# Strassen-Winograd weight sums by accumulating DMA, with a new sign convention, stage order and placement of the decay work

A Trainium2 kernel in Tile, reviewed for correctness before it was run.

## The reference

~~~python
import math
import jax, jax.numpy as jnp
from jax import lax
import numpy as np
D_MODEL = 1024
BATCH = 1
SEQ = 512
DEPTH = 1
PLE_DIM = 256
EPS = 1e-6
GLA_HEADS = 4
GLA_DK = D_MODEL // 2 // GLA_HEADS
GLA_DV = D_MODEL // GLA_HEADS
GLA_RANK = 16
GLA_TAU = 16.0
GLA_CHUNK = 64
GLA_QK_W = GLA_HEADS * GLA_DK
GLA_V_W = GLA_HEADS * GLA_DV
ATT_GROUPS = ((128, 1), (512, 4), (2048, 16))
ATT_HEADS_PER_GROUP = 4
ATT_HEAD_DIM = 128
N_ATT_GROUPS = len(ATT_GROUPS)
N_ATT_HEADS = N_ATT_GROUPS * ATT_HEADS_PER_GROUP
ATT_W = ATT_HEADS_PER_GROUP * ATT_HEAD_DIM
ATT_BLOCK = 128
REL_BUCKETS = 32
REL_MAX_DIST = 2048
D_FF = 4 * D_MODEL
NEG_INF = -1e30
SPLIT_SIZES = (GLA_QK_W, GLA_QK_W, GLA_V_W, GLA_V_W, GLA_RANK,
               N_ATT_GROUPS * 3 * ATT_W, 2 * D_MODEL)
IN_COLS = sum(SPLIT_SIZES)
kernel_name = "hybrid_gla_dilated_attn_gated_block"
def rmsnorm(x, g):
    xf = x.astype(jnp.float32)
    y = xf * lax.rsqrt(jnp.mean(xf * xf, axis=-1, keepdims=True) + EPS)
    return (y * g.astype(jnp.float32)).astype(x.dtype)
def _split_cols(h, sizes):
    offsets = np.cumsum(np.array(sizes))[:-1].tolist()
    return jnp.split(h, offsets, axis=-1)
def _t5_causal_bucket(n):
    max_exact = REL_BUCKETS // 2
    nf = np.maximum(n, 1).astype(np.float32)
    large = max_exact + (np.log(nf / max_exact) / np.log(REL_MAX_DIST / max_exact)
                         * (REL_BUCKETS - max_exact)).astype(np.int32)
    large = np.minimum(large, REL_BUCKETS - 1)
    return np.where(n < max_exact, n, large).astype(np.int32)
def _group_bias(rel_bias, g, dil):
    qi = np.arange(ATT_BLOCK)[:, None]
    kj = np.arange(2 * ATT_BLOCK)[None, :]
    dist = np.maximum(qi + ATT_BLOCK - kj, 0) * dil
    bucket = _t5_causal_bucket(dist)
    tab = rel_bias[:, g * ATT_HEADS_PER_GROUP:(g + 1) * ATT_HEADS_PER_GROUP]
    return jnp.transpose(tab[bucket], (2, 0, 1)).astype(jnp.float32)
def gla_mixer(q, k, v, log_a):
    B, S, H, dk = q.shape
    dv = v.shape[-1]
    C = GLA_CHUNK
    N = S // C
    def chunk(t):
        return t.astype(jnp.float32).reshape(B, N, C, H, t.shape[-1]).transpose(0, 3, 1, 2, 4)
    q, k, v, g = chunk(q), chunk(k), chunk(v), chunk(log_a)
    b = jnp.cumsum(g, axis=3)
    b_last = b[:, :, :, -1:, :]
    q_dec = q * (dk ** -0.5) * jnp.exp(b)
    k_in = k * jnp.exp(-b)
    k_out = k * jnp.exp(b_last - b)
    causal = np.tril(np.ones((C, C), dtype=bool))
    attn = jnp.where(causal, jnp.einsum('bhncd,bhnsd->bhncs', q_dec, k_in), 0.0)
    o_intra = jnp.einsum('bhncs,bhnsv->bhncv', attn, v)
    upd = jnp.einsum('bhncd,bhncv->nbhdv', k_out, v)
    decay = jnp.exp(b_last[:, :, :, 0, :]).transpose(2, 0, 1, 3)
    def step(state, inp):
        dec, u = inp
        return dec[..., None] * state + u, state
    _, states = lax.scan(step, jnp.zeros((B, H, dk, dv), jnp.float32), (decay, upd))
    o_inter = jnp.einsum('bhncd,nbhdv->bhncv', q_dec, states)
    return (o_intra + o_inter).transpose(0, 2, 3, 1, 4).reshape(B, S, H, dv)
def dilated_attention(q, k, v, bias, dil, win_steps):
    B, S, H, hd = q.shape
    BLK = ATT_BLOCK
    L = S // dil
    nb = -(-L // BLK)
    Lp = nb * BLK
    Z = B * dil
    def sub(t):
        return t.reshape(B, L, dil, H, hd).transpose(0, 2, 3, 1, 4).reshape(Z, H, L, hd)
    qs = jnp.pad(sub(q), ((0, 0), (0, 0), (0, Lp - L), (0, 0))).reshape(Z, H, nb, BLK, hd)
    def kv_blocks(t):
        t = jnp.pad(sub(t), ((0, 0), (0, 0), (BLK, Lp - L), (0, 0))).reshape(Z, H, nb + 1, BLK, hd)
        return jnp.concatenate([t[:, :, :-1], t[:, :, 1:]], axis=3)
    kb, vb = kv_blocks(k), kv_blocks(v)
    qi = np.arange(BLK)[:, None]
    kj = np.arange(2 * BLK)[None, :]
    delta = qi + BLK - kj
    band = (delta >= 0) & (delta <= win_steps)
    valid = band[None] & ((np.arange(nb)[:, None, None] > 0) | (kj >= BLK)[None])
    logits = jnp.einsum('zhnqd,zhnkd->zhnqk', qs, kb).astype(jnp.float32) * (hd ** -0.5)
    logits = jnp.where(valid, logits + bias[:, None], NEG_INF)
    m = jnp.max(logits, axis=-1, keepdims=True)
    pexp = jnp.exp(logits - m)
    s = jnp.sum(pexp, axis=-1, keepdims=True)
    o = jnp.einsum('zhnqk,zhnkd->zhnqd', pexp, vb.astype(jnp.float32)) / s
    lse = (m + jnp.log(s))[..., 0]
    o = o.reshape(B, dil, H, Lp, hd)[:, :, :, :L].transpose(0, 3, 1, 2, 4).reshape(B, S, H, hd)
    lse = lse.reshape(B, dil, H, Lp)[..., :L].transpose(0, 3, 1, 2).reshape(B, S, H)
    return o, lse
def setup_inputs(seed: int = 0) -> dict:
    key = jax.random.key(seed)
    ks = jax.random.split(key, 20)
    def nrm(k, shape, scale):
        return jax.random.normal(k, shape, jnp.float32) * scale
    return {
        "x": nrm(ks[0], (BATCH, SEQ, D_MODEL), 1.0),
        "p": nrm(ks[1], (DEPTH, BATCH, SEQ, PLE_DIM), 1.0),
        "ln1": 1.0 + nrm(ks[2], (DEPTH, D_MODEL), 0.02),
        "w_in": nrm(ks[3], (DEPTH, D_MODEL, IN_COLS), D_MODEL ** -0.5),
        "w_a2": nrm(ks[4], (DEPTH, GLA_RANK, GLA_QK_W), GLA_RANK ** -0.5),
        "b_a": nrm(ks[5], (DEPTH, GLA_QK_W), 0.1),
        "gla_gn": 1.0 + nrm(ks[6], (DEPTH, GLA_V_W), 0.02),
        "w_o_gla": nrm(ks[7], (DEPTH, GLA_V_W, D_MODEL), GLA_V_W ** -0.5),
        "w_o_attn": nrm(ks[8], (DEPTH, ATT_W, D_MODEL), ATT_W ** -0.5),
        "w_out": nrm(ks[9], (DEPTH, D_MODEL, D_MODEL), D_MODEL ** -0.5),
        "ln2": 1.0 + nrm(ks[10], (DEPTH, D_MODEL), 0.02),
        "w_mlp1": nrm(ks[11], (DEPTH, D_MODEL, D_FF), D_MODEL ** -0.5),
        "w_mlp2": nrm(ks[12], (DEPTH, D_FF, D_MODEL), D_FF ** -0.5),
        "ln3": 1.0 + nrm(ks[13], (DEPTH, D_MODEL), 0.02),
        "w_pp": nrm(ks[14], (DEPTH, PLE_DIM, D_MODEL), PLE_DIM ** -0.5),
        "w_pg": nrm(ks[15], (DEPTH, D_MODEL, D_MODEL), D_MODEL ** -0.5),
        "rel_bias": nrm(ks[16], (REL_BUCKETS, N_ATT_HEADS), 0.5),
        "ln_f": 1.0 + nrm(ks[17], (D_MODEL,), 0.02),
    }
def reference(x, p, ln1, w_in, w_a2, b_a, gla_gn, w_o_gla, w_o_attn, w_out,
              ln2, w_mlp1, w_mlp2, ln3, w_pp, w_pg, rel_bias, ln_f):
    B, S, _ = x.shape
    for i in range(DEPTH):
        h = rmsnorm(x, ln1[i])
        hq, hk, hv, hr, ha, hatt, hgate = _split_cols(h @ w_in[i], SPLIT_SIZES)
        log_a = jax.nn.log_sigmoid((ha @ w_a2[i] + b_a[i]).astype(jnp.float32)) / GLA_TAU
        o = gla_mixer(hq.reshape(B, S, GLA_HEADS, GLA_DK),
                      hk.reshape(B, S, GLA_HEADS, GLA_DK),
                      hv.reshape(B, S, GLA_HEADS, GLA_DV),
                      log_a.reshape(B, S, GLA_HEADS, GLA_DK))
        o = o * lax.rsqrt(jnp.mean(o * o, axis=-1, keepdims=True) + EPS)
        o = o.reshape(B, S, GLA_V_W) * gla_gn[i].astype(jnp.float32) * jax.nn.silu(hr.astype(jnp.float32))
        y_gla = o.astype(x.dtype) @ w_o_gla[i]
        hatt = hatt.reshape(B, S, N_ATT_GROUPS, 3, ATT_HEADS_PER_GROUP, ATT_HEAD_DIM)
        outs, lses = [], []
        for g, (win, dil) in enumerate(ATT_GROUPS):
            o_g, lse_g = dilated_attention(hatt[:, :, g, 0], hatt[:, :, g, 1], hatt[:, :, g, 2],
                                           _group_bias(rel_bias, g, dil), dil, win // dil)
            outs.append(o_g)
            lses.append(lse_g)
        wts = jax.nn.softmax(jnp.stack(lses, axis=0), axis=0)
        o_att = jnp.sum(wts[..., None] * jnp.stack(outs, axis=0), axis=0).reshape(B, S, ATT_W)
        y_att = o_att.astype(x.dtype) @ w_o_attn[i]
        g_gla, g_att = jnp.split(hgate, 2, axis=-1)
        mix = (jax.nn.sigmoid(g_gla) * y_gla + jax.nn.sigmoid(g_att) * y_att) @ w_out[i]
        x = x + mix
        h2 = rmsnorm(x, ln2[i])
        x = x + jnp.square(jax.nn.relu(h2 @ w_mlp1[i])) @ w_mlp2[i]
        h3 = rmsnorm(x, ln3[i])
        x = x + jax.nn.sigmoid(h3 @ w_pg[i]) * (p[i] @ w_pp[i])
    return rmsnorm(x, ln_f)
_drawn_inputs = setup_inputs
def setup_inputs(seed=0):
    import zlib
    import numpy as np
    out = dict(_drawn_inputs(seed))
    spreads = {}
    factors = {'ln1': 4.029,
     'b_a': 3.896,
     'gla_gn': 8.0,
     'ln2': 12.282,
     'ln3': 200.0,
     'ln_f': 23.689,
     'rel_bias': 2.988,
     'p': 8.0,
     'w_pp': 8.0,
     'w_pg': 8.0}
    for name, (base, spread) in spreads.items():
        noise = np.random.default_rng([zlib.crc32(name.encode()), seed]).standard_normal(out[name].shape)
        drawn = base * np.exp(spread * noise) if base else spread * noise
        out[name] = __import__('jax').numpy.asarray(drawn.astype(out[name].dtype))
    for name, factor in factors.items():
        out[name] = (out[name] * factor).astype(out[name].dtype)
    return out
~~~

## The kernel before

This version passed the check below.

Parts that the change does not touch are left out, as marked.

~~~python
import math
from contextlib import ExitStack
import numpy as np
import concourse.bass as bass
import concourse.tile as tile
from concourse import mybir
from concourse._compat import with_exitstack
F32 = mybir.dt.float32
F32R = mybir.dt.float32r
I32 = mybir.dt.int32
AF = mybir.ActivationFunctionType
OP = mybir.AluOpType
AX = mybir.AxisListType
PSUM = bass.MemoryType.PSUM
DRAM = bass.MemoryType.DRAM
P = 128
T = 512
D = 1024
KC = D // P
EPS = 1e-6
NEG = -1e30
HD_SCALE = 128 ** -0.5
NS = 3
GQ, GK, GV, GR, GHA, ATT, GATE = 0, 512, 1024, 2048, 3072, 3088, 7696
def att_col(g, which):
    return ATT + (g * 3 + which) * 512
QUADS = ("quad", "quadt")
def weight_units():
# ... lines 29 to 37 left out
    def quad(name, src, col, kind="quad"):
        for m, k in ((0, 0), (1, 0), (1, 1), (0, 1)):
            u.append((f"{name}.A{m + 1}{k + 1}", kind, src, k, col + m * (P if kind == "quad" else 256)))
    fm("k0", "w_in", att_col(0, 1), 4)
    fm("q1", "w_in", att_col(1, 0), 4)
# ... lines 43 to 65 left out
        for kk in range(16):
            u.append((f"m2s{sub}.{kk}", "tm", "w_mlp2", kk * 2 * P, sub * 512))
    for j in range(2):
        u.append((f"pp{j}.0", "tm", "w_pp", 0, j * 512))
    for j in range(2):
        tm(f"pg{j}", "w_pg", j * 512)
    return u
UNITS = weight_units()
UNIT = {u[0]: i for i, u in enumerate(UNITS)}
STAGES = (("A11", "B11", "a"), ("S1", "T1", "c"), ("S2", "T2", "a"), ("A22", "T4", "d"), ("S3", "T3", "a"),
          ("A12", "B21", "b"), ("S4", "B22", "c"))
BEGIN = {0: (((0, 0), "a"),), 1: (((1, 1), "c"),), 2: (((0, 1), "a"),), 3: (((1, 0), "d"),)}
END = {4: (((1, 1), "a"), ((1, 0), "a")), 5: (((0, 0), "b"),), 6: (((0, 1), "c"),)}
def operand_order():
    names = []
    for name, kind, *_ in UNITS:
        if kind not in QUADS:
            names.append(name)
        elif name.endswith("A11"):
            names += [f"{name[:-3]}{a}" for a, _, _ in STAGES]
    return names
OPERANDS = operand_order()
OPERAND = {n: i for i, n in enumerate(OPERANDS)}
C_LN2, C_LN3, C_BA, C_GN, C_LN1, C_LO, C_N = 0, 8, 16, 20, 28, 36, 38
W0, W12 = 384, 256
NU, NW, PIECE, WAYS = 69, 5, 8, 2
NRAW = 6
NWARM = 8
@with_exitstack
def block_kernel(ctx, tc, xT, ws, pT, wts, wha, wa2, vec, lnf, rel, onehot, ident_d, mask_d, out):
    nc = tc.nc
    V, S, TE, SY, GP = nc.vector, nc.scalar, nc.tensor, nc.sync, nc.gpsimd
    const = ctx.enter_context(tc.tile_pool(name="const", bufs=1))
    wst = ctx.enter_context(tc.tile_pool(name="wst", bufs=NRAW))
    wsp = ctx.enter_context(tc.tile_pool(name="wsp", bufs=1))
    st = ctx.enter_context(tc.tile_pool(name="st", bufs=2))
    ar = ctx.enter_context(tc.tile_pool(name="ar", bufs=NU))
    mm = ctx.enter_context(tc.tile_pool(name="mm", bufs=4, space=PSUM))
    sm = ctx.enter_context(tc.tile_pool(name="sm", bufs=4, space=PSUM))
    dr = ctx.enter_context(tc.tile_pool(name="dr", bufs=1, space=DRAM))
    ctx.enter_context(tc.manual_schedule())
    def u32(name="u"):
        return ar.tile([P, T], F32, tag="u", name=name)
    def u32r(name="ur"):
        return ar.tile([P, T], F32R, tag="u", name=name)
    def mmt():
        return mm.tile([P, T], F32, tag="mm", name="mmt")
    def smt():
        return sm.tile([P, T], F32, tag="sm", name="smt")
    side, later = [], []
    def step():
        if later:
            later.pop(0)()
        if side:
            g = side.pop(0)
            if next(g, "end") != "end":
                side.insert(min(WAYS - 1, len(side)), g)
    def drain():
        while side or later:
            step()
    ready, raw = {}, {}
    done = [-3]
    def load(name):
        w = wst.tile([P, 1024], F32, tag="w", name="w")
        SY.dma_start(w, wts[UNIT[name]])
        return w
    def prepare(i):
        name = OPERANDS[i]
        if name in UNIT and UNITS[UNIT[name]][1] not in QUADS:
            raw[name] = load(name)
            return
        q, what = name.rsplit(".", 1)
        def t(x):
            return raw[f"{q}.{x}"]
        if what == "A11":
            for x in ("A11", "A21", "A22"):
                raw[f"{q}.{x}"] = load(f"{q}.{x}")
        elif what == "S1":
            w = raw[name] = wst.tile([P, 1024], F32, tag="w", name="w")
            V.tensor_tensor(w, t("A21"), t("A22"), op=OP.add)
        elif what == "S2":
            V.tensor_tensor(t("A21"), t("A11"), t("A21"), op=OP.subtract)
            raw[f"{q}.S3"] = t("A21")
            V.tensor_tensor(t("A11"), t("S1"), t("A11"), op=OP.subtract)
            raw[name] = t("A11")
        elif what == "A22":
            raw[f"{q}.A12"] = load(f"{q}.A12")
        elif what == "S4":
            V.tensor_tensor(t("S2"), t("A12"), t("S2"), op=OP.subtract)
            raw[name] = t("S2")
    def fetch(upto):
        while done[0] < min(upto, len(OPERANDS) - 1):
            i = done[0] = done[0] + 1
            if i >= 0:
                w, hi = ready[OPERANDS[i]]
                lo = wsp.tile([P, 1024], F32R, tag="lo", name="lo", bufs=NW - 1)
                V.tensor_tensor(lo, w, hi.bitcast(F32), op=OP.subtract)
                ready[OPERANDS[i]] = (hi, lo)
            if 0 <= i + 1 < len(OPERANDS):
                w = raw[OPERANDS[i + 1]]
                hi = wsp.tile([P, 1024], F32R, tag="hi", name="hi", bufs=NW)
                S.activation(hi, w, AF.Copy)
                ready[OPERANDS[i + 1]] = (w, hi)
            if 0 <= i + 2 < len(OPERANDS):
                prepare(i + 2)
    def weight(name, ahead=NW - 3):
        fetch(OPERAND[name] + ahead)
        return ready[name]
    def run(mms, n=PIECE, shared=False):
        for i in range(0, len(mms), n):
            for o, l, r, a, b in mms[i:i + n]:
                TE.matmul(o, lhsT=l, rhs=r, start=a, stop=b, skip_group_check=shared)
            step()
    def three(ps, pairs):
        res, n = [], len(pairs)
        for i, ((lh, ll), (rh, rl)) in enumerate(pairs):
            res += [(ps, lh, rh, i == 0, False), (ps, lh, rl, False, False), (ps, ll, rh, False, i == n - 1)]
# ... lines 183 to 185 left out
    def fm(name, rhs, off=0, w=None, ps=None):
        w = w or weight(name)
        ps = ps or mmt()
        run(three(ps, [(cols(w, slice(off + i * P, off + (i + 1) * P)), rhs[i]) for i in range(len(rhs))]))
        return ps
    def tmaj(name, lhs, evac, cls=False, tts=range(4)):
        n = len(lhs) // 2
        for i in range(n):
            weight(f"{name}.{i}", 0)
        for tt in tts:
            tok = slice(tt, T, 4) if cls else slice(tt * P, (tt + 1) * P)
            ps = mmt()
            mms = three(ps, [(cols(lhs[k], tok), cols(ready[f"{name}.{k // 2}"], slice((k % 2) * 512, (k % 2 + 1) * 512)))
                             for k in range(len(lhs))])
            if tt < 3:
                run(mms)
            else:
                for i in range(n):
                    run(mms[6 * i:6 * i + 6])
                    fetch(OPERAND[f"{name}.{n - 1}"] + i + 1 + (NW - 2 - n if n < 4 else 0))
            evac(tt, ps)
    HT = T // 2
    def halves(t):
        return slice(t * HT, (t + 1) * HT)
    def strassen(name, xo, finish, tm=False, scale=1.0, extra=None):
        bank, sums = {}, {}
        def stage(op, xname, b):
            wh, wl = weight(f"{name}.{op}")
            fresh = b not in bank
            if fresh:
                bank[b] = mmt()
            mms = []
            for pr in range(4):
                xh, xl = xo(xname, pr)
                for n in range(2):
                    o = bank[b][:, halves(n)]
                    if tm:
                        c, r = slice(n * P, (n + 1) * P), slice(pr * 256, (pr + 1) * 256)
                        three = ((xh[:, c], wh[:, r]), (xl[:, c], wh[:, r]), (xh[:, c], wl[:, r]))
                    else:
                        c = slice((2 * pr + n) * P, (2 * pr + n + 1) * P)
                        three = ((wh[:, c], xh), (wh[:, c], xl), (wl[:, c], xh))
                    for i, (l, r) in enumerate(three):
                        mms.append((o, l, r, fresh and not mms, pr == 3 and i == 2))
            run(mms, shared=True)
        def begin(c, b):
            def go():
                sums[c] = u32()
                S.activation(sums[c], bank[b], AF.Copy, scale=scale)
            later.insert(0, go)
        def end(c, b):
            later.append(lambda: finish(*c, sums[c], bank[b]))
        for i, s in enumerate(STAGES):
            stage(*s)
            for c, b in BEGIN.get(i, ()):
                begin(c, b)
            for c, b in END.get(i, ()):
                end(c, b)
            if extra:
                extra(i)
    def add(s, ps, scale=None):
        if scale is None:
            V.tensor_tensor(s, s, ps, op=OP.add)
        else:
            V.scalar_tensor_tensor(out=s, in0=ps, scalar=scale, in1=s, op0=OP.mult, op1=OP.add)
    def split_hi(x, col=None):
        hi = u32r()
        if col is None:
            S.activation(hi, x, AF.Copy)
        else:
            S.activation(hi, x, AF.Copy, scale=col)
        return hi
    def split_lo(x, hi, col=None):
        lo = u32r()
        if col is None:
            V.tensor_tensor(lo, x, hi.bitcast(F32), op=OP.subtract)
        else:
            V.scalar_tensor_tensor(out=lo, in0=x, scalar=col, in1=hi.bitcast(F32), op0=OP.mult, op1=OP.subtract)
        return hi, lo
    def split(x, col=None):
        return split_lo(x, split_hi(x, col), col)
    def split_later(x, res, j):
        def first():
            hi = split_hi(x)
            later.append(lambda: res.__setitem__(j, split_lo(x, hi)))
        later.append(first)
    def rsqrt(r, ms, n):
        v = st.tile([P, n], F32, tag=f"rv{n}", name="rv", bufs=4)
        V.tensor_scalar(v, ms, EPS, None, op0=OP.add)
        GP.tensor_tensor(r, v, mh[:, 0:n], op=OP.pow)
    def square(x):
        t = u32()
        S.activation(t, x, AF.Square, scale=1.0 / 32.0)
        return t
    def rms_tok(acc):
# ... lines 281 to 283 left out
        r = const.tile([P, 4], F32, name="rtok", bufs=3)
        rsqrt(r, ps[:, 0:4], 4)
        return r
    def rms_gen(acc, res, wait=0, gap=0):
# ... lines 288 to 301 left out
        bc = const.tile([P, T], F32, tag="rstd", name="rstd", bufs=2)
        S.activation(bc, pb, AF.Copy)
        res += [r, bc, pb]
    assert D == 32 * 32
    mh = const.tile([P, 4], F32, name="mh")
    V.memset(mh, -0.5)
    warm = const.tile([P, 4], F32, name="warm")
    S.activation(warm, mh, AF.Copy)
    xr, wr = [], []
    for k in range(KC):
# ... lines 312 to 317 left out
    ident = const.tile([P, P], F32, name="ident")
    SY.dma_start(ident, ident_d)
    cv = const.tile([P, C_N], F32, name="cv")
    SY.dma_start(cv, vec)
    whs = const.tile([P, KC, 32], F32, name="whs")
    SY.dma_start(whs, wha)
    ones = const.tile([P, P], F32, name="ones")
    GP.memset(ones, 1.0)
    ones_r = const.tile([P, P], F32R, name="ones_r")
    S.activation(ones_r, ones, AF.Copy)
    pw = smt()
    for _ in range(NWARM):
        TE.matmul(pw[:, 0:P], lhsT=ones, rhs=ones, start=True, stop=True)
    rst = u32()
    GP.memset(rst, 1.0)
    GP.memset(rst[:, ::64], 0.0)
    xsr = []
    acc, sq = None, None
    q0ps = [mmt() for _ in range(NS)]
    for k in range(KC):
        x, ln = xr[k], wr[k][:, NS * P:NS * P + 1]
        hi, lo = u32r(), u32r()
        c = slice(0, NS * P)
        S.activation(hi[:, c], wr[k][:, c], AF.Copy)
        xh = split_hi(x, ln)
        V.tensor_tensor(lo[:, c], wr[k][:, c], hi[:, c].bitcast(F32), op=OP.subtract)
        xsr.append(split_lo(x, xh, ln))
        if k == 1:
            acc = sq
        elif k > 1:
            V.tensor_tensor(acc, acc, sq, op=OP.add)
        sq = square(x)
        xh, xl = xsr[k]
        for i in range(NS):
# ... lines 352 to 354 left out
            TE.matmul(q0ps[i], lhsT=lo[:, c], rhs=xh, start=False, stop=k == KC - 1)
    V.tensor_tensor(acc, acc, sq, op=OP.add)
    for k in range(KC):
        V.tensor_scalar(whs[:, k, :], whs[:, k, :], wr[k][:, NS * P:NS * P + 1], None, op0=OP.mult)
    fetch(0)
    norm1, low, zin = [], [], []
    mask = const.tile([P, P], I32, name="mask")
    WB = W0 + 2 * W12
    bias0, bias12 = [], []
    xn, xs, tx = [], [None] * KC, {}
    def renorm():
        for j in range(KC + 1):
            if j < KC:
                t = u32()
                V.scalar_tensor_tensor(out=t, in0=xr[j], scalar=cv[:, C_LN1 + j:C_LN1 + j + 1], in1=norm1[1],
                                       op0=OP.mult, op1=OP.mult)
                xn.append((t, split_hi(t)))
            if j:
                xs[j - 1] = split_lo(*xn[j - 1])
            yield
    def xsums():
        for g in range(2):
            t1, t2, t3, t4 = (u32() for _ in range(4))
            for p in range(2):
                x0, x1 = (xn[4 * g + 2 * p + k][0] for k in range(2))
                o = halves(p)
                V.tensor_tensor(t1[:, o], x0[:, halves(1)], x0[:, halves(0)], op=OP.subtract)
                V.tensor_tensor(t2[:, o], x1[:, halves(1)], t1[:, o], op=OP.subtract)
                yield
                V.tensor_tensor(t3[:, o], x1[:, halves(1)], x0[:, halves(1)], op=OP.subtract)
                V.tensor_tensor(t4[:, o], x1[:, halves(0)], t2[:, o], op=OP.subtract)
                yield
            names, ts, hi = ("T1", "T2", "T3", "T4"), (t1, t2, t3, t4), [split_hi(t1)]
            for i in range(4):
                if i < 3:
                    hi.append(split_hi(ts[i + 1]))
                tx[names[i], g] = split_lo(ts[i], hi[i])
                yield
    def xs_op(name, pr):
        if name in ("B11", "B21", "B22"):
            return cols(xs[2 * pr + int(name[1]) - 1], halves(int(name[2]) - 1))
        return cols(tx[name, pr // 2], halves(pr % 2))
    def setup():
        yield from rms_gen([acc], norm1)
        side.append(renorm())
        GP.dma_start(mask, mask_d)
        wa = u32()
        GP.dma_start(wa, wa2)
        ra = u32()
        V.memset(ra[0:33, 0:12], NEG)
        GP.dma_start(ra[0:32, 0:12], rel)
        ohs = []
        for o, w in ((0, W0), (W0, 2 * W12)):
            oh = u32()
            GP.dma_start(oh[0:33, 0:w], onehot[:, o:o + w])
            ohs.append(oh)
        yield
# ... lines 412 to 416 left out
        V.tensor_tensor(ha, pha, norm1[1], op=OP.mult)
        yield
        wb = u32r()
        wah = split_hi(wa)
        V.tensor_scalar(wa, wa, cv[:, C_LO:C_LO + 1], None, op0=OP.mult)
        V.scalar_tensor_tensor(out=wb, in0=wah.bitcast(F32), scalar=cv[:, C_LO + 1:C_LO + 2], in1=wa,
                               op0=OP.mult, op1=OP.add)
        zin.extend([wb, split(ha)])
        yield
        yield
        yield from decay()
        c_dram = dr.tile([4, WB], F32, name="c_dram")
        for g, (o, w) in enumerate(((0, W0), (W0, W12), (W0 + W12, W12))):
            pc = smt()
            oh = ohs[0] if g == 0 else ohs[1][:, (g - 1) * W12:g * W12]
            TE.matmul(pc[0:4, 0:w], lhsT=ra[0:33, 4 * g:4 * g + 4], rhs=oh[0:33, 0:w], start=True, stop=True)
            cs = u32()
            V.tensor_copy(cs[0:4, 0:w], pc[0:4, 0:w])
            GP.dma_start(c_dram[:, o:o + w], cs[0:4, 0:w])
            yield
        cb_dram = dr.tile([4, P, WB], F32, name="cb_dram")
        for h in range(4):
            GP.dma_start(cb_dram[h], c_dram[h:h + 1, :].to_broadcast([P, WB]))
        yield
        for h in range(4):
# ... lines 442 to 446 left out
            bias12.append(bt[:, 256:512])
            GP.dma_start(bt[:, 0:256], band(0, 256))
            for g in (0, 1):
                GP.dma_start(bt[:, 256 + g * P:256 + (g + 1) * P], band(W0 + g * W12, P))
        yield
    def cm(ap):
        return ap.rearrange("p (m c) -> p c m", c=4)
    def c3(ap):
        return ap.rearrange("p (c m) -> p c m", c=4)
    def qk0_evac(ps, scale):
        o = u32()
        V.scalar_tensor_tensor(out=o, in0=ps, scalar=scale, in1=norm1[1], op0=OP.mult, op1=OP.mult)
        return o
    def qk_cls(name, scale):
        res = []
        for j in range(4):
            o, ps = u32(), fm(f"{name}.{j}", xs)
            S.activation(c3(o), cm(ps), AF.Copy, scale=scale)
            res.append(o)
        return res
    def heads(name, scale, cls=False):
        res = [u32() for _ in range(4)]
        def finish(m, t, s, ps):
            for n in range(2):
                o, a, b = res[2 * n + m], s[:, halves(n)], ps[:, halves(n)]
                if cls:
                    o, a, b = c3(o)[:, :, t * 64:(t + 1) * 64], cm(a), cm(b)
                else:
                    o = o[:, halves(t)]
                if scale == 1.0:
                    V.tensor_tensor(o, a, b, op=OP.add)
                else:
                    V.scalar_tensor_tensor(out=o, in0=b, scalar=scale, in1=a, op0=OP.mult, op1=OP.add)
        strassen(name, xs_op, finish, scale=scale)
        return res
    def values(name, parts=False):
        res = {}
        def finish(m, t, s, ps):
            add(s, ps)
            res[m, t] = s
            if parts:
                split_later(s, res, (m, t))
        strassen(name, xs_op, finish, tm=True)
        return res
    def vproj(name):
        res = []
        def evac(tt, ps):
            o = u32()
            S.activation(o, ps, AF.Copy)
            res.append(o)
        tmaj(name, xs, evac, True)
        return res
    def softmax(ps, n0, bias, nm, sums, col, prob):
        p3 = ps.rearrange("p (a k) -> p a k", a=2)
        q3 = prob.rearrange("p (a k) -> p a k", a=2)
        if n0:
            for a, s in ((0, n0), (1, 0)):
                V.tensor_tensor(q3[:, a, s:], p3[:, a, s:], bias[:, s:], op=OP.add)
                V.tensor_reduce(nm[:, col + a:col + a + 1], q3[:, a, s:], axis=AX.X, op=OP.max, negate=True)
        else:
            V.tensor_tensor(q3, p3, bias[:, None, :].to_broadcast([P, 2, 256]), op=OP.add)
            V.tensor_reduce(nm[:, col:col + 2], q3, axis=AX.X, op=OP.max, negate=True)
        def exps():
            for a, s in ((0, n0), (1, 0)):
                S.activation(q3[:, a, s:], q3[:, a, s:], AF.Exp, bias=nm[:, col + a:col + a + 1],
                             accum_out=sums[:, col + a:col + a + 1])
        later.append(exps)
    st12 = const.tile([P, 2, 16], F32, name="st12")
    st0 = const.tile([P, 2, 16], F32, name="st0")
    sn = const.tile([P, 2, 16], F32, name="sn")
    p12, p0 = [], []
    def scores12():
# ... lines 519 to 521 left out
                for a in range(2):
                    c = slice((2 * cp + a) * P, (2 * cp + a + 1) * P)
                    TE.matmul(ps[:, a * 256:a * 256 + P], lhsT=q1[h][:, c], rhs=k1[h][:, c], start=True, stop=True)
                    TE.matmul(ps[:, a * 256 + P:a * 256 + 256], lhsT=q2[h][:, c], rhs=k2[h][:, c],
                              start=True, stop=True)
                yield
                pr = u32()
                softmax(ps, 0, bias12[h], st12[:, 0, :], st12[:, 1, :], h * 4 + cp * 2, pr)
                p12.append(pr)
        yield
        yield
        s_dram = dr.tile([8, T], F32, name="s_dram")
        GP.dma_start(s_dram.rearrange("r (m c) -> m r c", c=4), st12.rearrange("p s (h c) -> p (s h) c", c=4))
        s_row = u32()
        GP.dma_start(s_row[0:32, 0:P], s_dram.rearrange("r (b t) -> (r b) t", b=4))
        for _ in range(6):
            yield
        pst = smt()
        TE.transpose(pst[:, 0:32], s_row[0:32, 0:P], ident[0:32, 0:32])
        yield
        V.tensor_copy(sn.rearrange("p a b -> p (a b)"), pst[:, 0:32])
    def scores0():
        for h in range(4):
            for bp in range(2):
                ps = smt()
                for a in range(2):
                    b = 2 * bp + a
                    lo = 0 if b else P
                    TE.matmul(ps[:, a * 256 + lo:a * 256 + 256], lhsT=q0[h][:, b * P:(b + 1) * P],
                              rhs=k0[h][:, (b - 1) * P + lo:(b + 1) * P], start=True, stop=True)
                yield
                pr = u32()
                softmax(ps, P if bp == 0 else 0, bias0[h], st0[:, 0, :], st0[:, 1, :], h * 4 + bp * 2, pr)
                p0.append(pr)
    cn0 = const.tile([P, 16], F32, name="cn0")
    cc = const.tile([P, 4, 4], F32, name="cc")
    def weights():
        def small(name):
            return st.tile([P, 16], F32, tag=name, name=name, bufs=1)
        nmx, e0, e1, e2, dn, cn1 = (small(n) for n in ("nmx", "e0", "e1", "e2", "dn", "cn1"))
        V.tensor_tensor(nmx, st0[:, 0, :], sn[:, 0, :], op=OP.min)
        V.tensor_tensor(e0, nmx, st0[:, 0, :], op=OP.subtract)
        V.tensor_tensor(e1, nmx, sn[:, 0, :], op=OP.subtract)
        S.activation(e0, e0, AF.Exp)
        S.activation(e1, e1, AF.Exp)
# ... lines 567 to 569 left out
        V.tensor_tensor(dn, e1, sn[:, 1, :], op=OP.mult)
        V.tensor_tensor(dn, dn, e2, op=OP.add)
        V.reciprocal(dn, dn)
        V.tensor_tensor(cn0, e0, dn, op=OP.mult)
# ... lines 574 to 580 left out
        k_dram = dr.tile([4, T], F32, name="k_dram")
        GP.dma_start(k_dram.rearrange("h (b t) -> (h b) t", b=4), ct[0:16, 0:P])
        GP.dma_start(cc, k_dram.rearrange("h (m c) -> m h c", c=4))
        for _ in range(4):
            yield
# ... lines 586 to 589 left out
    def pv(h):
# ... lines 591 to 601 left out
        for i in range(5):
            if i:
                sb = u32()
                S.activation(sb[:, los[i - 1][0]:], pt[:, los[i - 1][0]:], AF.Copy)
                sbs.append(sb)
            if i == 4:
# ... lines 608 to 633 left out
    gb_ = []
    def decay():
        for h in range(4):
            pz = smt()
# ... lines 638 to 659 left out
    def gla(h):
# ... lines 661 to 670 left out
        dec = st.tile([P, 8], F32, tag=f"dec{h}", name="dec", bufs=1)
        dab = st.tile([P, 4], F32, tag=f"dab{h}", name="dab", bufs=1)
# ... lines 673 to 725 left out
        V.tensor_copy(s[1], pu[:, 0:256])
        V.scalar_tensor_tensor(out=s[2], in0=s[1], scalar=dab[:, 1:2], in1=pu[:, 256:512], op0=OP.mult, op1=OP.add)
        pu = smt()
        mm3(pu[:, 0:256], kt, slice(2 * P, 3 * P), vh[2], True, True)
        yield
        V.scalar_tensor_tensor(out=s[3], in0=s[2], scalar=dab[:, 2:3], in1=pu[:, 0:256], op0=OP.mult, op1=OP.add)
        for p in range(1, 4):
            S.activation(ss[p][:, 0:256], s[p], AF.Copy)
        yield
        for p in range(1, 4):
            V.tensor_tensor(ss[p][:, 256:512], s[p], ss[p][:, 0:256].bitcast(F32), op=OP.subtract)
        yield
        sq, r, on, po = [], [], [], []
        for half in range(2):
            sq.append(st.tile([P, 2], F32, tag="gsq", name="gsq", bufs=4))
            r.append(st.tile([P, 2], F32, tag="grs", name="grs", bufs=4))
            on.append(u32())
        def outs(half):
            po.append(smt())
            for a in range(2):
# ... lines 746 to 749 left out
                if p:
                    mm3(o, qps, c, (ss[p][:, 0:256], ss[p][:, 256:512]), False, True)
        def sums(half):
            for a in range(2):
                c = slice(a * 256, (a + 1) * 256)
                S.activation(on[half][:, c], po[half][:, c], AF.Square, scale=1.0 / 16.0,
                             accum_out=sq[half][:, a:a + 1])
        def scaled(half):
            for a in range(2):
                c = slice(a * 256, (a + 1) * 256)
                S.activation(on[half][:, c], po[half][:, c], AF.Copy, scale=r[half][:, a:a + 1])
        outs(0)
        yield
        sums(0)
        outs(1)
        yield
        rsqrt(r[0], sq[0], 2)
        sums(1)
        yield
        scaled(0)
# ... lines 770 to 773 left out
    def gla_out(h):
        for f in range(2):
# ... lines 776 to 783 left out
            split_later(rg[j], og, j)
    side.append(setup())
    q0t = fm("q0.3", xsr, ps=smt())
    q0 = [qk0_evac(p, HD_SCALE) for p in q0ps + [q0t]]
    k0 = [qk0_evac(fm(f"k0.{j}", xsr), 1.0) for j in range(4)]
    drain()
    side.append(scores0())
    side.append(xsums())
    q1 = qk_cls("q1", HD_SCALE)
    k1 = qk_cls("k1", 1.0)
    drain()
    q2 = heads("q2", HD_SCALE, True)
    k2 = heads("k2", 1.0, True)
    drain()
    side.append(scores12())
    v1 = vproj("v1")
    v2 = vproj("v2")
    drain()
    side.append(weights())
    v0 = values("v0")
    drain()
    side.extend(pv(h) for h in range(4))
    gq = heads("gq", HD_SCALE)
    gk = heads("gk", 1.0)
    gv = [values("gv0", True)]
    drain()
    side.extend(gla(h) for h in range(2))
    y_dram = dr.tile([KC, P, T], F32, name="y_dram")
    for j in range(KC):
        y = u32()
        S.activation(y, fm(None, oa, (j % 2) * 512, weight(f"oa.{j // 2}")), AF.Copy)
        GP.dma_start(y_dram[j], y)
    rg, tb, ga = [], [], []
    def gates(name, i, res, make):
        new = [u32() for _ in range(4)]
        res.extend(new)
        def finish(m, t, s, ps):
            add(s, ps)
            later.append(lambda: make([4 * i + 2 * n + m for n in range(2)], [new[2 * n + m][:, halves(t)] for n in range(2)], s, t))
        strassen(f"{name}{i}", xs_op, finish)
    def silu(js, outs, s, t):
        g = u32()
        S.activation(g, s, AF.Sigmoid)
        def mult():
            for n in range(2):
                V.tensor_tensor(outs[n], s[:, halves(n)], g[:, halves(n)], op=OP.mult)
        later.append(mult)
    def sigmoid(js, outs, s, t):
        for n in range(2):
            S.activation(outs[n], s[:, halves(n)], AF.Sigmoid)
    for i in range(2):
        gates("r", i, rg, silu)
    gv.append(values("gv1", True))
    while later:
        later.pop(0)()
    side.extend(gla(h) for h in range(2, 4))
    side.extend(gla_out(h) for h in range(4))
    for i in range(2):
        gates("gb", i, tb, sigmoid)
    def merge(j):
        y = u32()
        GP.dma_start(y, y_dram[j])
        def mult():
            V.tensor_tensor(tb[j], tb[j], y, op=OP.mult)
        return mult
    while later:
        later.pop(0)()
    later.extend(merge(j) for j in range(KC))
    for i in range(2):
        gates("ga", i, ga, sigmoid)
    drain()
    mix = [None] * KC
    for j in range(KC):
        py = fm(f"og.{j}", og)
        V.tensor_tensor(ga[j], py, ga[j], op=OP.mult)
        V.tensor_tensor(tb[j], tb[j], ga[j], op=OP.add)
        if j < KC - 1:
            split_later(tb[j], mix, j)
        else:
            mix[j] = split(tb[j])
    drain()
    xx = []
    for j in range(KC):
        t = u32()
        GP.dma_start(t, xT[j * P:(j + 1) * P, :])
        xx.append(t)
    def normed(j, col, res, acc):
        x, c = xx[j], cv[:, col + j:col + j + 1]
        def first():
            hi, sq = split_hi(x, c), square(x)
            def second():
                res[j] = split_lo(x, hi, c)
                if j:
                    V.tensor_tensor(acc[0], acc[0], sq, op=OP.add)
                else:
                    acc.append(sq)
            later.append(second)
        later.append(first)
    acc1, norm2 = [], []
    blk, xop = [None, None], {}
    def operand(name, g, x):
        xop[name, g] = split(x)
    def x1_tile(j):
        x, c = xx[j], cv[:, C_LN2 + j:C_LN2 + j + 1]
        g, p, k = j // 4, j % 4 // 2, j % 2
        def first():
            if blk[g] is None:
                blk[g] = [[u32(), u32()], [u32(), u32()]]
            for t in range(2):
                V.tensor_scalar(blk[g][k][t][:, halves(p)], x[:, halves(t)], c, None, op0=OP.mult)
            sq = square(x)
            if j:
                V.tensor_tensor(acc1[0], acc1[0], sq, op=OP.add)
            else:
                acc1.append(sq)
        def left():
            (b11, b12), _ = blk[g]
            operand("B11", g, b11)
            t1 = u32()
            V.tensor_tensor(t1, b12, b11, op=OP.subtract)
            operand("T1", g, t1)
            blk[g].append(t1)
        names, srcs, his = ("T2", "T4", "T3", "B21", "B22"), [], []
        def sums():
            (_, b12), (b21, b22), t1 = blk[g]
            t2, t3, t4 = u32(), u32(), u32()
            V.tensor_tensor(t2, b22, t1, op=OP.subtract)
            his.append(split_hi(t2))
            V.tensor_tensor(t4, b21, t2, op=OP.subtract)
            V.tensor_tensor(t3, b22, b12, op=OP.subtract)
            srcs.extend((t2, t4, t3, b21, b22))
        def splits(i):
            def go():
                if i < 4:
                    his.append(split_hi(srcs[i + 1]))
                xop[names[i], g] = split_lo(srcs[i], his[i])
            return go
        return [first] + {2: [left], 3: [sums] + [splits(i) for i in range(5)]}.get(j % 4, [])
    for j in range(KC):
        ps = fm(f"wo.{j}", mix)
        V.tensor_tensor(xx[j], xx[j], ps, op=OP.add)
        later.extend(x1_tile(j))
    while len(later) > 5:
        step()
    side.append(rms_gen(acc1, norm2, 6, 2))
    hid = [None] * 32
    def x1_op(name, pr):
        return cols(xop[name, pr // 2], halves(pr % 2))
    def quad(q):
        def finish(m, t, s, ps):
            add(s, ps)
            def scale():
                o = s.rearrange("p (n t) -> p n t", n=2)
                V.scalar_tensor_tensor(out=o, in0=o, scalar=0.0,
                                       in1=norm2[1][:, None, halves(t)].to_broadcast([P, 2, HT]),
                                       op0=OP.max, op1=OP.mult)
            def act():
                for n in range(2):
                    j = 4 * q + 2 * n + m
                    if hid[j] is None:
                        hid[j] = u32()
                    S.activation(hid[j][:, halves(t)], s[:, halves(n)], AF.Square)
            later.extend([scale, act])
        def extra(i):
            if i in (3, 4):
                later.append(lambda: hid_split(i - 3))
        strassen(f"m1q{q}", x1_op, finish, extra=extra if q == 7 else None)
    hs = {}
    def hid_split(k):
        if k < 32:
            hs[k] = split(hid[k])
    for q in range(8):
        quad(q)
        if q == 0 and not norm2:
            drain()
    for k in (2, 3):
# ... lines 960 to 963 left out
    for sub in range(2):
        pss = [mmt() if sub == 0 else smt() for _ in range(4)]
        for kk in range(16):
            wh, wl = weight(f"m2s{sub}.{kk}")
# ... lines 968 to 975 left out
            for k in (2 * kk + 4, 2 * kk + 5):
                hid_split(k if k < 32 or sub else k - 32)
            if sub == 1 and kk == 8:
                for k in range(2):
                    t = u32()
                    GP.dma_start(t, pT[k * P:(k + 1) * P, :])
                    pt.append(split(t))
                for g in range(2):
                    t = u32()
                    GP.dma_start(t, lnf[:, g * 512:(g + 1) * 512].to_broadcast([P, 512]))
                    lnb.append(t)
        for o in range(4):
            j = 4 * sub + o
            V.tensor_tensor(xx[j], xx[j], pss[o], op=OP.add)
            normed(j, C_LN3, x2s, acc2)
    while later:
        step()
    pps = []
    def evac_pp(tt, ps):
        t = u32()
        S.activation(t, ps, AF.Copy)
        pps.append(t)
    x2t, rt3 = [], []
# ... lines 999 to 1015 left out
    ss2 = const.tile([P, 12], F32, name="ss2")
    sp2 = const.tile([P, 4], F32, name="sp2")
    fr = const.tile([P, 4], F32, name="fr")
# ... lines 1019 to 1079 left out
def _layout(inputs):
# ... lines 1081 to 1100 left out
    wa2 = np.tile(f["w_a2"][0], (8, 1))
    vec = np.concatenate([v.reshape(-1, P).T for v in (f["ln2"][0], f["ln3"][0],
                                                       f["b_a"][0], f["gla_gn"][0], f["ln1"][0])]
                         + [np.tile(np.repeat(np.float32([[0, 1], [1, -1]]), 16, axis=0), (4, 1))], axis=1)
# ... lines 1105 to 1121 left out
def kernel(**inputs):
# ... lines 1123 to 1126 left out
    for name, a in _layout(inputs).items():
        arrays[f"in_{name}_dram"] = a
        args.append(nc.dram_tensor(f"in_{name}_dram", a.shape, mybir.dt.from_np(a.dtype), kind="ExternalInput").ap())
    args.append(nc.dram_tensor("out_0_dram", (T, D), F32, kind="ExternalOutput").ap())
# ... lines 1131 to 1135 left out
~~~

## The change

The weight-side sums of each Strassen-Winograd product become plain additions, so S1 and S3 can be formed by accumulating DMAs from the GpSimd queue and only S2 and S4 stay on the Vector engine. To allow this, the second block row is computed negated, the T operands change sign to match, and the negation is undone in `begin` and `add`. The stages are reordered so that S3 comes last, weights are loaded one operand earlier, and S1 is started five operands ahead. The GLA decay work moves out of setup and runs beside the group 1 and 2 scores, and the y stores move to the ACT queue.

~~~diff
--- before.py
+++ after.py
@@ -71,12 +71,13 @@
         tm(f"pg{j}", "w_pg", j * 512)
     return u
 UNITS = weight_units()
 UNIT = {u[0]: i for i, u in enumerate(UNITS)}
-STAGES = (("A11", "B11", "a"), ("S1", "T1", "c"), ("S2", "T2", "a"), ("A22", "T4", "d"), ("S3", "T3", "a"),
-          ("A12", "B21", "b"), ("S4", "B22", "c"))
-BEGIN = {0: (((0, 0), "a"),), 1: (((1, 1), "c"),), 2: (((0, 1), "a"),), 3: (((1, 0), "d"),)}
-END = {4: (((1, 1), "a"), ((1, 0), "a")), 5: (((0, 0), "b"),), 6: (((0, 1), "c"),)}
+STAGES = (("A11", "B11", "a"), ("S1", "T1", "c"), ("A22", "T4", "d"), ("S2", "T2", "a"), ("A12", "B21", "b"),
+          ("S4", "B22", "c"), ("S3", "T3", "a"))
+BEGIN = {0: (((0, 0), "a"),), 1: (((1, 1), "c"),), 2: (((1, 0), "d"),), 3: (((0, 1), "a"),)}
+END = {4: (((0, 0), "b"),), 5: (((0, 1), "c"),), 6: (((1, 1), "a"), ((1, 0), "a"))}
+LEAD = 5
 def operand_order():
     names = []
     for name, kind, *_ in UNITS:
         if kind not in QUADS:
@@ -85,8 +86,9 @@
             names += [f"{name[:-3]}{a}" for a, _, _ in STAGES]
     return names
 OPERANDS = operand_order()
 OPERAND = {n: i for i, n in enumerate(OPERANDS)}
+EARLY = {max(i - LEAD, 0): n[:-4] for n, i in OPERAND.items() if n.endswith(".A11")}
 C_LN2, C_LN3, C_BA, C_GN, C_LN1, C_LO, C_N = 0, 8, 16, 20, 28, 36, 38
 W0, W12 = 384, 256
 NU, NW, PIECE, WAYS = 69, 5, 8, 2
 NRAW = 6
@@ -123,37 +125,31 @@
     def drain():
         while side or later:
             step()
     ready, raw = {}, {}
-    done = [-3]
+    done = [-4]
     def load(name):
         w = wst.tile([P, 1024], F32, tag="w", name="w")
         SY.dma_start(w, wts[UNIT[name]])
         return w
     def prepare(i):
         name = OPERANDS[i]
-        if name in UNIT and UNITS[UNIT[name]][1] not in QUADS:
+        if i in EARLY:
+            q = EARLY[i]
+            w = raw[f"{q}.S1"] = load(f"{q}.A21")
+            GP.dma_start(w, wts[UNIT[f"{q}.A22"]], accum_op=OP.add)
+        if name in UNIT:
             raw[name] = load(name)
-            return
-        q, what = name.rsplit(".", 1)
-        def t(x):
-            return raw[f"{q}.{x}"]
-        if what == "A11":
-            for x in ("A11", "A21", "A22"):
-                raw[f"{q}.{x}"] = load(f"{q}.{x}")
-        elif what == "S1":
-            w = raw[name] = wst.tile([P, 1024], F32, tag="w", name="w")
-            V.tensor_tensor(w, t("A21"), t("A22"), op=OP.add)
-        elif what == "S2":
-            V.tensor_tensor(t("A21"), t("A11"), t("A21"), op=OP.subtract)
-            raw[f"{q}.S3"] = t("A21")
-            V.tensor_tensor(t("A11"), t("S1"), t("A11"), op=OP.subtract)
-            raw[name] = t("A11")
-        elif what == "A22":
-            raw[f"{q}.A12"] = load(f"{q}.A12")
+    def sums(i):
+        q, _, what = OPERANDS[i].rpartition(".")
+        if what == "S2":
+            w = raw[f"{q}.S2"] = raw[f"{q}.S1"]
+            V.tensor_tensor(w, w, raw[f"{q}.A11"], op=OP.add)
+            w = raw[f"{q}.S3"] = raw[f"{q}.A11"]
+            GP.dma_start(w, wts[UNIT[f"{q}.A21"]], accum_op=OP.add)
         elif what == "S4":
-            V.tensor_tensor(t("S2"), t("A12"), t("S2"), op=OP.subtract)
-            raw[name] = t("S2")
+            w = raw[f"{q}.S4"] = raw[f"{q}.S2"]
+            V.tensor_tensor(w, w, raw[f"{q}.A12"], op=OP.add)
     def fetch(upto):
         while done[0] < min(upto, len(OPERANDS) - 1):
             i = done[0] = done[0] + 1
             if i >= 0:
@@ -166,9 +162,11 @@
                 hi = wsp.tile([P, 1024], F32R, tag="hi", name="hi", bufs=NW)
                 S.activation(hi, w, AF.Copy)
                 ready[OPERANDS[i + 1]] = (w, hi)
             if 0 <= i + 2 < len(OPERANDS):
-                prepare(i + 2)
+                sums(i + 2)
+            if 0 <= i + 3 < len(OPERANDS):
+                prepare(i + 3)
     def weight(name, ahead=NW - 3):
         fetch(OPERAND[name] + ahead)
         return ready[name]
     def run(mms, n=PIECE, shared=False):
@@ -230,9 +228,9 @@
             run(mms, shared=True)
         def begin(c, b):
             def go():
                 sums[c] = u32()
-                S.activation(sums[c], bank[b], AF.Copy, scale=scale)
+                S.activation(sums[c], bank[b], AF.Copy, scale=-scale if c[0] else scale)
             later.insert(0, go)
         def end(c, b):
             later.append(lambda: finish(*c, sums[c], bank[b]))
         for i, s in enumerate(STAGES):
@@ -242,13 +240,13 @@
             for c, b in END.get(i, ()):
                 end(c, b)
             if extra:
                 extra(i)
-    def add(s, ps, scale=None):
-        if scale is None:
-            V.tensor_tensor(s, s, ps, op=OP.add)
+    def add(m, out, s, ps, scale=1.0):
+        if scale == 1.0:
+            V.tensor_tensor(out, s, ps, op=OP.subtract if m else OP.add)
         else:
-            V.scalar_tensor_tensor(out=s, in0=ps, scalar=scale, in1=s, op0=OP.mult, op1=OP.add)
+            V.scalar_tensor_tensor(out=out, in0=ps, scalar=-scale if m else scale, in1=s, op0=OP.mult, op1=OP.add)
     def split_hi(x, col=None):
         hi = u32r()
         if col is None:
             S.activation(hi, x, AF.Copy)
@@ -371,19 +369,21 @@
                 xn.append((t, split_hi(t)))
             if j:
                 xs[j - 1] = split_lo(*xn[j - 1])
             yield
+    def minus(o, a, b):
+        V.scalar_tensor_tensor(out=o, in0=a, scalar=-1.0, in1=b, op0=OP.mult, op1=OP.subtract)
     def xsums():
         for g in range(2):
             t1, t2, t3, t4 = (u32() for _ in range(4))
             for p in range(2):
                 x0, x1 = (xn[4 * g + 2 * p + k][0] for k in range(2))
                 o = halves(p)
-                V.tensor_tensor(t1[:, o], x0[:, halves(1)], x0[:, halves(0)], op=OP.subtract)
-                V.tensor_tensor(t2[:, o], x1[:, halves(1)], t1[:, o], op=OP.subtract)
+                V.tensor_tensor(t1[:, o], x0[:, halves(0)], x0[:, halves(1)], op=OP.subtract)
+                minus(t2[:, o], t1[:, o], x1[:, halves(1)])
                 yield
                 V.tensor_tensor(t3[:, o], x1[:, halves(1)], x0[:, halves(1)], op=OP.subtract)
-                V.tensor_tensor(t4[:, o], x1[:, halves(0)], t2[:, o], op=OP.subtract)
+                minus(t4[:, o], t2[:, o], x1[:, halves(0)])
                 yield
             names, ts, hi = ("T1", "T2", "T3", "T4"), (t1, t2, t3, t4), [split_hi(t1)]
             for i in range(4):
                 if i < 3:
@@ -422,10 +422,8 @@
         V.scalar_tensor_tensor(out=wb, in0=wah.bitcast(F32), scalar=cv[:, C_LO + 1:C_LO + 2], in1=wa,
                                op0=OP.mult, op1=OP.add)
         zin.extend([wb, split(ha)])
         yield
-        yield
-        yield from decay()
         c_dram = dr.tile([4, WB], F32, name="c_dram")
         for g, (o, w) in enumerate(((0, W0), (W0, W12), (W0 + W12, W12))):
             pc = smt()
             oh = ohs[0] if g == 0 else ohs[1][:, (g - 1) * W12:g * W12]
@@ -472,18 +470,15 @@
                 if cls:
                     o, a, b = c3(o)[:, :, t * 64:(t + 1) * 64], cm(a), cm(b)
                 else:
                     o = o[:, halves(t)]
-                if scale == 1.0:
-                    V.tensor_tensor(o, a, b, op=OP.add)
-                else:
-                    V.scalar_tensor_tensor(out=o, in0=b, scalar=scale, in1=a, op0=OP.mult, op1=OP.add)
+                add(m, o, a, b, scale)
         strassen(name, xs_op, finish, scale=scale)
         return res
     def values(name, parts=False):
         res = {}
         def finish(m, t, s, ps):
-            add(s, ps)
+            add(m, s, s, ps)
             res[m, t] = s
             if parts:
                 split_later(s, res, (m, t))
         strassen(name, xs_op, finish, tm=True)
@@ -527,10 +522,12 @@
                 yield
                 pr = u32()
                 softmax(ps, 0, bias12[h], st12[:, 0, :], st12[:, 1, :], h * 4 + cp * 2, pr)
                 p12.append(pr)
-        yield
-        yield
+        done12 = []
+        later.append(lambda: done12.append(1))
+        while not done12:
+            yield
         s_dram = dr.tile([8, T], F32, name="s_dram")
         GP.dma_start(s_dram.rearrange("r (m c) -> m r c", c=4), st12.rearrange("p s (h c) -> p (s h) c", c=4))
         s_row = u32()
         GP.dma_start(s_row[0:32, 0:P], s_dram.rearrange("r (b t) -> (r b) t", b=4))
@@ -795,8 +792,9 @@
     q2 = heads("q2", HD_SCALE, True)
     k2 = heads("k2", 1.0, True)
     drain()
     side.append(scores12())
+    side.append(decay())
     v1 = vproj("v1")
     v2 = vproj("v2")
     drain()
     side.append(weights())
@@ -811,15 +809,15 @@
     y_dram = dr.tile([KC, P, T], F32, name="y_dram")
     for j in range(KC):
         y = u32()
         S.activation(y, fm(None, oa, (j % 2) * 512, weight(f"oa.{j // 2}")), AF.Copy)
-        GP.dma_start(y_dram[j], y)
+        S.dma_start(y_dram[j], y)
     rg, tb, ga = [], [], []
     def gates(name, i, res, make):
         new = [u32() for _ in range(4)]
         res.extend(new)
         def finish(m, t, s, ps):
-            add(s, ps)
+            add(m, s, s, ps)
             later.append(lambda: make([4 * i + 2 * n + m for n in range(2)], [new[2 * n + m][:, halves(t)] for n in range(2)], s, t))
         strassen(f"{name}{i}", xs_op, finish)
     def silu(js, outs, s, t):
         g = u32()
@@ -899,20 +897,20 @@
         def left():
             (b11, b12), _ = blk[g]
             operand("B11", g, b11)
             t1 = u32()
-            V.tensor_tensor(t1, b12, b11, op=OP.subtract)
+            V.tensor_tensor(t1, b11, b12, op=OP.subtract)
             operand("T1", g, t1)
             blk[g].append(t1)
-        names, srcs, his = ("T2", "T4", "T3", "B21", "B22"), [], []
+        names, srcs, his = ("T4", "T2", "B21", "B22", "T3"), [], []
         def sums():
             (_, b12), (b21, b22), t1 = blk[g]
             t2, t3, t4 = u32(), u32(), u32()
-            V.tensor_tensor(t2, b22, t1, op=OP.subtract)
-            his.append(split_hi(t2))
-            V.tensor_tensor(t4, b21, t2, op=OP.subtract)
+            minus(t2, t1, b22)
+            minus(t4, t2, b21)
+            his.append(split_hi(t4))
             V.tensor_tensor(t3, b22, b12, op=OP.subtract)
-            srcs.extend((t2, t4, t3, b21, b22))
+            srcs.extend((t4, t2, b21, b22, t3))
         def splits(i):
             def go():
                 if i < 4:
                     his.append(split_hi(srcs[i + 1]))
@@ -930,9 +928,9 @@
     def x1_op(name, pr):
         return cols(xop[name, pr // 2], halves(pr % 2))
     def quad(q):
         def finish(m, t, s, ps):
-            add(s, ps)
+            add(m, s, s, ps)
             def scale():
                 o = s.rearrange("p (n t) -> p n t", n=2)
                 V.scalar_tensor_tensor(out=o, in0=o, scalar=0.0,
                                        in1=norm2[1][:, None, halves(t)].to_broadcast([P, 2, HT]),
~~~

## The check

The check is the build for the chip, then a run in the instruction-level simulator with its race detector on. The run must end, and the outputs must be finite and agree with the reference within bounds. The ways it can end:

A. it passes
B. a data race: two accesses to the same memory (SBUF, PSUM or DRAM) that nothing orders, a PSUM bank conflict among them
C. a semaphore race: a wait that different increments can meet, or an increment or clear that is not ordered with a wait and can change what the wait sees
D. deadlock or hang: instructions wait on each other for ever, whether the build finds the cycle, the simulator stops, or the run times out
E. NaN or inf turns up in an output or on the way
F. wrong values: finite, but they differ from the reference by more than the check allows
G. a read of memory that was never written or still holds another tile's data, or an access out of bounds
H. the build refuses the kernel: no space, an operand or instruction that the hardware rules do not allow, or a check of the builder such as low-precision accumulation
I. the chip stops the program with an error

## The review, before the run

**Algebra.** Put A21' = -A21 and A22' = -A22 in the usual Winograd form.
- The code gives S1 = -S1', S2 = A11+A21+A22 = -S2', S3 = A11+A21 = S3' and S4 = A12+S2 = S4'.
- On the x side t1 = B11-B12 = -T1. `minus` computes -a-b, so t2 = T1-B22 = -T2 and t4 = T2-B21. t3 is unchanged.
- S1·T1, S2·T2, S3·T3 and S4·B22 therefore equal the primed products. A22·t4 equals A22'·(B21-T2), which is the old P4.
- Row 0 is right and row 1 is negated. `scale=-scale if c[0] else scale` and `add` (subtract, or `-scale if m`) undo it. `heads`, `values`, `gates` and `quad` all pass `m`. `x1_tile` uses the same signs.

**PSUM banks.**
- Bank a holds P1, then P1+P6, then +P7. Bank c holds P5, then +P3.
- Every `begin` goes to the front of `later`, so it is emitted in the next stage's first step, before that bank is written again.
- After stage 6 bank a still has pending readers; before the change c did, and in the m1 quads b too. The next product's first bank finds d free, and both pending finishes run in its stage 0. Four `mm` slots suffice, also going into m2.

**Raw weight ring (6 slots).** Let A11 be operand b. Iteration i runs lo[i], hi[i+1], sums(i+2), prepare(i+3).
- The S1/S2/S4 tile lives from b-8 to b+5, A11/S3 from b-3 to b+6, A22 from b-1 to b+2, and A12 from b+1 to b+4.
- With a period of 7 the peak is 5 tiles. The borders with `tm` and `oa` units reach 4.
- The S2 sum comes after lo[S1] in iteration b+1, and the S4 sum after lo[S2] in b+3. The accumulate into A11 comes after lo[A11] and after the S2 sum has read it. hi[S3] is four iterations later.
- Each in-place update is an ordinary Tile write-after-read or write-after-write dependency.

**Accumulating DMA.** It is issued from `GP`, fp32 to fp32, with 1024 elements per partition. The Trainium skill's DMA page allows accumulate only on the software path, which this is. The destination was loaded by an earlier DMA on the same tile, so Tile orders the two. The data waits on GP point backward in program order, so by themselves they cannot form a cycle.

**Python-time order.**
- m1q0 starts with five splits left in `later`. T4 and T2 are split in stage 0, and B22 and T3 by the end of stage 1. Each precedes its use in stages 2 to 6.
- The first `scale` now reads `norm2[1]` at step 17 instead of 18, so `rms_gen(acc1, norm2, 6, 2)` must finish within 16 calls. With zero wait and gap it finishes within 3 (q0.3 gives only three steps), so 11 to 15 is plausible.
- `done12` makes the st12 store follow the last `exps` in emission order.

**u pool (69 slots).** This deserves the least trust.
- Before v1, `zin` (3) and `rst` (1) replace what are probably four `gb_` tiles, so earlier phases stay level.
- At the second `scores12` call: xs+tx 32, p0 8, q/k 16, bias 4, new prob 1, zin+rst 4, total 65. That leaves four for the first decay head's temporaries. Later calls free q/k tiles faster than v1 and v2 fill.
- The reorder raises the r0→r1 transient from 8 to 9 tiles, when gla(0) and gla(1) should be nearly done. gb1 rises by one or two for a couple of steps.
- m1 peaks near 67: 28 operands, 8 xx, hid and sums. The B11 tiles of the last quad go free after its stage 0.
- The decay and gla bodies are partly unseen, so a build-time slot deadlock cannot be excluded.

**`sm` banks.** `scores12` holds one bank. Decay should hold one per head in flight, against four slots.

**Small items.** `S.dma_start(y_dram[j], y)` is a plain HWDGE store on a tracked DRAM tile. Magnitudes of the S and T sums are unchanged, so rounding is comparable.

Chances: A 76%, B 3%, C 1%, D 9%, E 1%, F 4%, G 1%, H 4%, I 1%.

Forecast: A.

## The result

The version passed the check. It also gave the right result on a Trainium2 chip.

## An earlier try

An earlier version of this change read memory that it had not written, or went out of bounds:

~~~text
RuntimeError: Attempt to read data for sbuf tensor st12_323 (id: 78) accessed memory that's partially uninitialized
~~~

From that version to this one:

~~~diff
--- before.py
+++ after.py
@@ -517,20 +517,22 @@
                 for a in range(2):
                     c = slice((2 * cp + a) * P, (2 * cp + a + 1) * P)
                     TE.matmul(ps[:, a * 256:a * 256 + P], lhsT=q1[h][:, c], rhs=k1[h][:, c], start=True, stop=True)
                     TE.matmul(ps[:, a * 256 + P:a * 256 + 256], lhsT=q2[h][:, c], rhs=k2[h][:, c],
                               start=True, stop=True)
                 yield
                 pr = u32()
                 softmax(ps, 0, bias12[h], st12[:, 0, :], st12[:, 1, :], h * 4 + cp * 2, pr)
                 p12.append(pr)
-        yield
-        yield
+        done12 = []
+        later.append(lambda: done12.append(1))
+        while not done12:
+            yield
         s_dram = dr.tile([8, T], F32, name="s_dram")
         GP.dma_start(s_dram.rearrange("r (m c) -> m r c", c=4), st12.rearrange("p s (h c) -> p (s h) c", c=4))
         s_row = u32()
         GP.dma_start(s_row[0:32, 0:P], s_dram.rearrange("r (b t) -> (r b) t", b=4))
         for _ in range(6):
             yield
         pst = smt()
         TE.transpose(pst[:, 0:32], s_row[0:32, 0:P], ident[0:32, 0:32])
         yield
~~~

## Which parts matter

Each of these was run through the same check:

- the change without its part at lines 134 to 234 (from `if name in UNIT and UNITS[UNIT[name]][1] not in QUADS:`) of the kernel before: gave wrong values ("output 0 (1, 512, 1024): relative error 1.307e+00 (under 2e-2 is asked for); farthest at (0, 167, 618): 79.83821868896484 for -68.72645568847656")
- the change without its part at lines 531 to 815 (from `yield`) of the kernel before: was refused by the build ("IndexError: list index out of range /   line 187, in fm: run(three(ps, [(cols(w, slice(off + i * P, off + (i + 1) * P)), rhs[i]) for i in range(len(rhs))])) /   line 176, in run: step()")

## Why

**The st12 store.** In `softmax`, the `tensor_reduce` that fills `st12[:, 0, :]` is emitted at once. The sums in `st12[:, 1, :]` are written only by `accum_out` inside `exps`, which waits in `later`. `GP.dma_start(s_dram.rearrange(...), st12...)` reads both halves.

Tile tracks dependencies in the order in which the code emits instructions, so a store emitted before the last `exps` has no earlier write of those sums to wait for. The earlier try kept two `yield`s there and failed with "accessed memory that's partially uninitialized" on `st12_323`. That run decides this place.

`step()` pops one entry of `later` and then advances one generator. With `scores12` alone, two yields cover two pops, and each call adds one entry, so the last `exps` is out in time. With `side.append(decay())` the two generators alternate, which gives four pops while both live. The last `exps` must therefore have stood behind a longer backlog.

`drain()` had emptied `later`, `vproj` adds nothing, and `scores12` adds one per call, so the extra entries must come from `decay`. Its body is left out, so this is inference. `later.append(lambda: done12.append(1))` stands behind the last `exps` in the same queue, and `while not done12` waits for it whatever the backlog.

**Where decay runs.** The change removes `yield from decay()` from `setup`. Without the part that contains `side.append(decay())`, nothing calls `decay`. That run stopped with "IndexError: list index out of range" in a `step()` under `fm`. A read of an unfilled list such as `gb_` fits, but the reading line is not shown. That part also holds `done12` and the y store, so the run says nothing separate about them.

**Signs.** The weight sums become S1 = A21+A22, S2 = S1+A11, S3 = A11+A21 and S4 = A12+S2. This is the old scheme with A21 and A22 negated, up to the signs of S1 and S2. T1, T2 and T4 change sign through `minus` and the swapped `t1`. Row 1 comes out negated, and `scale=-scale if c[0] else scale` with `OP.subtract if m` undoes it.

The run without the part at lines 134 to 234 put back the old weight sums and the old `begin` scale but kept the new T signs and the new `add`. It gave "relative error 1.307e+00". Old S2 = S1-A11 against the negated T2 flips a product, and row 1 gets `s - ps` without the negated `s`. The run does not say which mismatch weighs most.

**In-place weight tiles.** With A11 at operand b, the S2 sum is emitted in iteration b+1, after `lo` of S1 in that iteration. The accumulate into A11's tile follows in the same call, after `lo` of A11 (iteration b) and after the S2 sum has read the tile. `hi` of S3 comes at b+5. The S4 sum comes at b+3, after `lo` of S2.

Tile turns these into waits, and the race detector was silent. Issuing the accumulate before the S2 sum would have put A21 into S2 a second time (not run).

**Pipeline start and slots.** `done = [-4]` makes the first iteration i = -3, so `prepare(0)` is called. Leaving -3 would skip operand 0 and miss its `raw` entry (not run). Inside adjacent quads at most five of the six `wst` slots are live.

**Not settled.** The pass shows that the 69-slot `u` pool suffices, but not by how much. No run isolates the new `STAGES` order, `LEAD`, or the move of the y store to `S.dma_start`.

## On a chip

The version gave the right result on a Trainium2 chip, so for this run little is left open. The Trainium skill's page "DMA: Bandwidth & Descriptors" says an accumulating DMA loses another write to the same bytes that lands between its read and its write. Here correctness rests on the waits Tile draws around the two `accum_op=OP.add` transfers; those waits are not printed here.

## The review in hindsight

The forecast was right. Two steps decided it. The algebra tied the weight sums, the T signs, `begin` and `add` together, and the run with one side of it put back to the old form confirms that they must agree. The iteration count for the six-slot ring showed every in-place update after the last read of the old contents.

The line "`done12` makes the st12 store follow the last `exps` in emission order" is correct and names the place where the earlier try failed. It is thin, though: it does not say that two yields would no longer do. The shown code suggests checking that, since the wait counted steps while `side.append(decay())` added a second possible producer to the shared `later` queue.

Least trust went to the `u` pool, with estimates such as "m1 peaks near 67". The pass closes that doubt without confirming the figures. The remark that `rms_gen` would finish in time was called "plausible" and was not closed by a line either.

## What to carry to other kernels

When work is deferred through a shared queue, let a consumer wait for a marker queued behind its producer, not for a fixed number of steps. Adding another generator beside it can lengthen the backlog, and the read is then emitted before the write. When a sign convention changes, follow every factor and every evacuation together, because half of such a change can give finite but wrong values. For sums formed in place by an accumulating DMA, list the last reader of the old contents and the first reader of the new ones, and check that the update is emitted between them and that waits order it against both.
